# A change to a kernel

A Trainium2 kernel in Tile for eight cores. Each change is traced through the code before it is run; then its result is given, and at the end why.

## The inputs

From the reference program:

~~~python
D_MODEL = 1024
BATCH = 1
SEQ = 512
DEPTH = 1
CHUNK = 64
LEFT_CHUNKS = 8
BAND = LEFT_CHUNKS + 1
EPS = 1e-5
D_FF = 2816
SSD_HEADS = 16
SSD_HEAD_DIM = 64
SSD_INNER = SSD_HEADS * SSD_HEAD_DIM
SSD_GROUPS = 2
SSD_STATE = 128
CONV_WIDTH = 4
CONV_DIM = SSD_INNER + 2 * SSD_GROUPS * SSD_STATE
ATT_HEADS = 8
ATT_HEAD_DIM = 64
ATT_INNER = ATT_HEADS * ATT_HEAD_DIM
MAX_REL = 256
MIX_WIDTH = SSD_INNER + ATT_INNER
PROJ_DIM = SSD_INNER + CONV_DIM + SSD_HEADS + 3 * ATT_INNER
kernel_name = "hybrid_ssd_chunkattn_macaron_block"
_drawn_inputs = setup_float32
def setup_float32(seed: int = 0) -> dict:
    key = jax.random.key(0)
    ks = jax.random.split(key, 24)
    def nrm(k, shape, scale):
        return jax.random.normal(k, shape, jnp.float32) * scale
    def gain(k, n):
        return 1.0 + nrm(k, (DEPTH, n), 0.02)
    u = jax.random.uniform(ks[10], (DEPTH, SSD_HEADS), jnp.float32)
    dt0 = jnp.exp(u * (np.log(0.1) - np.log(0.001)) + np.log(0.001))
    dt_bias = dt0 + jnp.log(-jnp.expm1(-dt0))
    a_log = jnp.log(jax.random.uniform(ks[11], (DEPTH, SSD_HEADS), jnp.float32, 1.0, 16.0))
    return {
        "x": nrm(ks[0], (BATCH, SEQ, D_MODEL), 1.0),
        "ffn1_norm": gain(ks[1], D_MODEL),
        "ffn1_w_gate": nrm(ks[2], (DEPTH, D_MODEL, D_FF), D_MODEL ** -0.5),
        "ffn1_w_up": nrm(ks[3], (DEPTH, D_MODEL, D_FF), D_MODEL ** -0.5),
        "ffn1_w_down": nrm(ks[4], (DEPTH, D_FF, D_MODEL), D_FF ** -0.5),
        "mix_norm": gain(ks[5], D_MODEL),
        "w_in": nrm(ks[6], (DEPTH, D_MODEL, PROJ_DIM), D_MODEL ** -0.5),
        "conv_w": nrm(ks[7], (DEPTH, CONV_WIDTH, CONV_DIM), CONV_WIDTH ** -0.5),
        "conv_b": nrm(ks[8], (DEPTH, CONV_DIM), 0.02),
        "dt_bias": dt_bias,
        "a_log": a_log,
        "d_skip": 1.0 + nrm(ks[12], (DEPTH, SSD_HEADS), 0.1),
        "ssd_norm": gain(ks[13], SSD_INNER),
        "rel_bias": nrm(ks[14], (DEPTH, ATT_HEADS, 2 * MAX_REL + 1), 0.1),
        "w_out": nrm(ks[15], (DEPTH, MIX_WIDTH, D_MODEL), MIX_WIDTH ** -0.5),
        "ffn2_norm": gain(ks[16], D_MODEL),
        "ffn2_w_gate": nrm(ks[17], (DEPTH, D_MODEL, D_FF), D_MODEL ** -0.5),
        "ffn2_w_up": nrm(ks[18], (DEPTH, D_MODEL, D_FF), D_MODEL ** -0.5),
        "ffn2_w_down": nrm(ks[19], (DEPTH, D_FF, D_MODEL), D_FF ** -0.5),
        "final_norm": 1.0 + nrm(ks[20], (D_MODEL,), 0.02),
    }
def setup_float32(seed=0):
    import zlib
    import numpy as np
    out = dict(_drawn_inputs(seed))
    spreads = {}
    factors = {'ffn1_norm': 5.128,
     'mix_norm': 2.827,
     'conv_b': 13.781,
     'ssd_norm': 25.174,
     'rel_bias': 24.893,
     'ffn2_norm': 22.628,
     'final_norm': 25.744,
     'd_skip': 36.316}
    for name, (base, spread) in spreads.items():
        noise = np.random.default_rng([zlib.crc32(name.encode()), seed]).standard_normal(out[name].shape)
        drawn = base * np.exp(spread * noise) if base else spread * noise
        out[name] = __import__('jax').numpy.asarray(drawn.astype(out[name].dtype))
    for name, factor in factors.items():
        out[name] = (out[name] * factor).astype(out[name].dtype)
    return out
def setup_inputs():
    return {k: jnp.asarray(v).astype(jnp.bfloat16) for k, v in setup_float32(0).items()}
~~~

## The kernel

This version passes the check below.

~~~python
from concourse import mybir, bass
BF = mybir.dt.bfloat16
F32 = mybir.dt.float32
ALU = mybir.AluOpType
ACT = mybir.ActivationFunctionType
AX = mybir.AxisListType
D = 1024
SEQ = 512
FF = 2816
FPC = FF // 8
MT = [(0, 128), (128, 128), (256, 96)]
PROJ = 4112
EPS = 1e-5
NEG = -1e30
T, To, C, J, W = 256, 32, 4, 2, 256
ALL8 = [list(range(8))]
def input_shard_spec():
    core = ("core_a", "core_b", "hbm")
    return {
        "ffn1_w_gate": (None, None, core),
        "ffn1_w_down": (None, core, None),
        "ffn1_w_up": (None, None, core),
        "ffn2_w_gate": (None, None, core),
        "ffn2_w_up": (None, None, core),
    }
class K:
    def __init__(self, tc, ins, outs):
        self.tc, self.nc, self.ins, self.out = tc, tc.nc, ins, outs[0]
        self.table = None
    def sb(self, shape, dt, name):
        return self.cp.tile(shape, dt, name=name)
    def masks(self):
        nc = self.nc
        g = nc.gpsimd
        def fill_where(t, n, expr_base, cm, step, op, fill):
            g.affine_select(
                out=t, in_=t, pattern=[[step, n]], compare_op=op, fill=fill, base=expr_base, channel_multiplier=cm
            )
        self.identf = self.sb([128, 128], F32, "identf")
        g.memset(self.identf[:], 0.0)
        fill_where(self.identf[:], 128, 0, 1, -1, ALU.not_equal, 1.0)
        self.ident = self.sb([128, 128], BF, "ident")
        self.flip = self.sb([128, 128], BF, "flip")
        g.memset(self.flip[:], 0.0)
        fill_where(self.flip[:], 128, -127, 1, 1, ALU.not_equal, 1.0)
        self.tri = self.sb([128, 128], F32, "tri")
        g.memset(self.tri[:], 1.0)
        fill_where(self.tri[:], 128, 0, -1, 1, ALU.is_ge, 0.0)
        self.ones = self.sb([128, 128], F32, "ones")
        g.memset(self.ones[:], 1.0)
        self.onesr = self.sb([1, T], BF, "onesr")
        g.memset(self.onesr[:], 1.0)
        self.onesb = self.sb([128, 128], BF, "onesb")
        g.memset(self.onesb[:], 1.0)
        self.ntri = self.sb([128, 128], F32, "ntri")
        g.memset(self.ntri[:], 1.0)
        fill_where(self.ntri[:], 128, -1, 1, -1, ALU.is_ge, 0.0)
        self.maskn = self.sb([128, 128], F32, "maskn")
        g.memset(self.maskn[:], 0.0)
        fill_where(self.maskn[:], 128, 0, -1, 1, ALU.is_ge, NEG)
        self.mhalf = self.sb([128, 1], F32, "mhalf")
        g.memset(self.mhalf[:], -0.5)
        for n_tok in (To,):
            c = self.sb([128, 128], F32, "comb")
            g.memset(c[:], 0.0)
            n = 128 // n_tok
            for k in range(-(n - 1), n):
                fill_where(c[:], 128, k * n_tok, 1, -1, ALU.not_equal, 1.0)
            self.comb = c
    def load_early(self):
        nc, ins = self.nc, self.ins
        sp, ac = nc.sync, nc.scalar
        self.switch("silu_and_others")
        self.spid = spid = sp.partition_id()
        apid = ac.partition_id()
        self.paced = []
        self.wo = self.sb([128, 8, D], BF, "wo")
        self.x64 = self.sb([64, D], BF, "x64")
        sp.dma_start(out=self.x64[0:32, :], in_=ins["x"][0, bass.ds(spid * To, To), :])
        ac.dma_start(out=self.x64[32:64, :], in_=ins["x"][0, bass.ds(T + apid * To, To), :])
        self.nrows = self.sb([32, 128], BF, "nrows")
        self.crows = self.sb([12, 128], BF, "crows")
        self.cbrow = self.sb([1, 384], BF, "cbrow")
        for i, n in enumerate(("ffn1_norm", "mix_norm", "ffn2_norm", "ssd_norm")):
            ac.dma_start(out=self.nrows[8 * i : 8 * i + 8, :], in_=ins[n][0, :].rearrange("(k p) -> k p", p=128))
        self.wgu = [self.sb([128, 2, 4, FPC], BF, f"gu{q}") for q in range(2)]
        self.load_gu("ffn1")
    def load_small(self):
        nc, ins, sp, pid = self.nc, self.ins, self.nc.sync, self.spid
        offs = [pid * 128, 1024 + (pid // 4) * 128, 1280 + (pid // 4) * 128]
        for i, o in enumerate(offs):
            sp.dma_start(out=self.crows[4 * i : 4 + 4 * i, :], in_=ins["conv_w"][0, :, bass.ds(o, 128)])
            sp.dma_start(
                out=self.cbrow[:, 128 * i : 128 * i + 128], in_=ins["conv_b"][0, bass.ds(o, 128)].unsqueeze(0)
            )
        self.hd = self.sb([128, 8], BF, "hd")
        sp.dma_start(out=self.hd[:, 0:2], in_=ins["dt_bias"][0:1, bass.ds(pid * 2, 2)].to_broadcast([128, 2]))
        sp.dma_start(out=self.hd[:, 2:4], in_=ins["a_log"][0:1, bass.ds(pid * 2, 2)].to_broadcast([128, 2]))
        for h in range(2):
            sp.dma_start(
                out=self.hd[h * 64 : (h + 1) * 64, 4:5],
                in_=ins["d_skip"][0:1, bass.ds(pid * 2 + h, 1)].to_broadcast([64, 1]),
            )
        self.er = self.sb([1, 640], BF, "ext_row")
        sp.dma_start(out=self.er[:, 0:384], in_=ins["rel_bias"][0, bass.ds(pid, 1), 129:513])
    def load_toe(self):
        self.toe = self.sb([128, 512], BF, "toe")
        a = self.ext[0:1, 0:512]
        self.nc.gpsimd.dma_start(out=self.toe[:], in_=bass.AP(a.tensor, a.offset, [[1, 128], [1, 512]]))
    def wdma(self, out, in_):
        d = self.nc.sync.dma_start(out=out, in_=in_)
        self.paced.append(d)
        if len(self.paced) > 2:
            self.tc.add_manual_dep(
                d.ins,
                self.paced[-3].ins.name,
                mybir.DependencyInfo(mybir.DependencyClass.Sync, mybir.DependencyReason.DATA),
                reason="pacing",
            )
    def load_gu(self, f):
        for q in range(2):
            for j, n in enumerate(("gate", "up")):
                w = self.ins[f"{f}_w_{n}"][0, q * 512 : (q + 1) * 512, :].rearrange("(k p) c -> p k c", p=128)
                if f == "ffn1":
                    self.paced.append(self.nc.sync.dma_start(out=self.wgu[q][:, j], in_=w))
                else:
                    self.wdma(out=self.wgu[q][:, j], in_=w)
    def load_down1(self):
        self.wd1 = []
        for m, (o, n) in enumerate(MT):
            t = self.sb([n, D], BF, f"wd1{m}")
            self.wdma(out=t[:], in_=self.ins["ffn1_w_down"][0, o : o + n, :])
            self.wd1.append(t)
    def load_down2(self):
        w = self.ins["ffn2_w_down"][0].rearrange("(r f) d -> f r d", r=8)
        self.wd2 = []
        for m, (o, n) in enumerate(MT):
            t = self.sb([n, 8, D], BF, f"wd2{m}")
            for h in range(8):
                self.wdma(out=t[:, h, :], in_=w[o : o + n, h, :])
            self.wd2.append(t)
    def load_win(self):
        sp, p = self.nc.sync, self.spid
        w = self.ins["w_in"][0].rearrange("(k p) c -> p k c", p=128)
        specs = [
            ("vd", [(0, 2576 + 1024 + p * 64, 64), (64, 2560 + p * 2, 2)], 66),
            ("qk", [(0, 2576 + p * 64, 64), (64, 2576 + 512 + p * 64, 64)], 128),
            ("B", [(0, 2048 + (p // 4) * 128, 128)], 128),
            ("C", [(0, 2304 + (p // 4) * 128, 128)], 128),
            ("x", [(0, 1024 + p * 128, 128)], 128),
            ("z", [(0, p * 128, 128)], 128),
        ]
        self.win = {}
        for n, parts, width in specs:
            t = self.sb([128, 8, width], BF, f"win_{n}")
            for o, off, cnt in parts:
                self.wdma(out=t[:, :, o : o + cnt], in_=w[:, :, bass.ds(off, cnt)])
            self.win[n] = t
    def load_late(self):
        ins = self.ins
        self.woa = self.sb([128, 4, D], BF, "woa")
        for r in range(8):
            self.wdma(out=self.wo[:, r, :], in_=ins["w_out"][0, 128 * r : 128 * r + 128, :])
        for r in range(4):
            self.wdma(out=self.woa[:, r, :], in_=ins["w_out"][0, 1024 + 128 * r : 1152 + 128 * r, :])
    def load_final(self):
        self.fnw = self.sb([128, W], BF, "fnw")
        for c in range(C):
            self.wdma(
                out=self.fnw[c * To : (c + 1) * To, :],
                in_=self.ins["final_norm"][c * W : (c + 1) * W].unsqueeze(0).to_broadcast([To, W]),
            )
    def switch(self, name):
        if self.table != name:
            self.nc.scalar.preload_act_table_set(name)
            self.table = name
    def silu(self, *a, **k):
        self.switch("silu_and_others")
        self.nc.scalar.activation(*a, ACT.Silu, **k)
    def tanh(self, out, in_, **k):
        if self.table not in ("silu_and_others", "exp_and_others"):
            self.switch("exp_and_others")
        self.nc.scalar.activation(out, in_, ACT.Tanh, **k)
    def half_silu(self, out, p, scale):
        th = self.wp.tile([128, T], F32, name="th")
        self.tanh(th[:], p, scale=scale)
        self.nc.vector.scalar_tensor_tensor(out, th[:], 1.0, p, ALU.add, ALU.mult)
    def explog(self, out, in_, f, **k):
        if f == ACT.Ln:
            self.switch("natural_log_exp_and_others")
        elif self.table not in ("natural_log_exp_and_others", "exp_and_others"):
            self.switch("exp_and_others")
        self.nc.scalar.activation(out, in_, f, **k)
    def next_sem(self):
        s = self.cc.sems[self.semi]
        self.semi += 1
        return s
    def send(self, dst, src, **pat):
        sem = self.next_sem()
        inc = self.cc.remote_dma_broadcast_einops(dst, src, remote_sem=sem, **pat)
        self.cc.wait_inc(sem, inc, acquire=[dst])
    def gather(self, dst, src):
        self.send(dst[:], src[:], repeat="R p f -> S p R f")
    def scatter(self, dst, src):
        self.send(dst[:], src[:], rearrange="R p S f -> S p R f")
    def rstd(self, ms_psum, n, tag):
        nc = self.nc
        ms = self.wp.tile([128, 1], F32, name=f"ms{tag}")
        nc.vector.tensor_scalar(ms[:n], ms_psum, 1.0 / D, EPS, ALU.mult, ALU.add)
        r = self.wp.tile([128, 1], F32, name=f"rstd{tag}")
        nc.gpsimd.tensor_tensor(r[:n], ms[:n], self.mhalf[:n], ALU.pow)
        return r
    def start(self, gs):
        nc = self.nc
        self.vec = self.sb([128, 44], F32, "vec")
        g = gs[0]
        junk = self.wo[0:64, 0, :]
        ss = self.wp.tile([64, 1], F32, name="ss64")
        nc.scalar.activation(junk, self.x64[:], ACT.Square, accum_out=ss[:])
        px = g.tp()
        for k in range(8):
            nc.tensor.transpose(px[:, k * 64 : (k + 1) * 64], self.x64[:, k * 128 : (k + 1) * 128], self.ident[0:64, 0:64])
        r = self.rstd(ss[:], 64, "s")
        xn = self.wo[0:64, 1, :]
        nc.vector.tensor_scalar(xn, self.x64[:], r[0:64, 0:1], None, ALU.mult)
        pv = gs[1].tp()
        nc.tensor.transpose(pv[:, 0:32], self.nrows[:], self.ident[0:32, 0:32])
        nc.vector.tensor_copy(self.vec[:, 0:32], pv[:, 0:32])
        pt = gs[1].tp()
        for k in range(8):
            nc.tensor.transpose(pt[:, k * 64 : (k + 1) * 64], xn[:, k * 128 : (k + 1) * 128], self.ident[0:64, 0:64])
        def pick(p, i):
            v = p[:, 0:512].rearrange("p (c j t) -> p j c t", c=C, j=J)
            return v[:, :, :, i * To : (i + 1) * To]
        for i, g in enumerate(gs):
            hs = self.xp.tile([128, W], BF, name=f"hs{g.gi}")
            nc.vector.tensor_tensor(hs[:].rearrange("p (j c t) -> p j c t", j=J, c=C), pick(pt, i), g.wcols(0), ALU.mult)
            self.gather(g.ha, hs)
        for i, g in enumerate(gs):
            g.xT = self.xp.tile([128, W], BF, name=f"xT{g.gi}")
            nc.vector.tensor_copy(g.xT[:].rearrange("p (j c t) -> p j c t", j=J, c=C), pick(px, i))
    def prep(self, g):
        nc = self.nc
        pv = g.tp()
        nc.tensor.transpose(pv[:, 0:12], self.crows[:], self.ident[0:12, 0:12])
        nc.vector.tensor_copy(self.vec[:, 32:44], pv[:, 0:12])
        nc.vector.tensor_scalar(self.cbrow[:], self.cbrow[:], 0.5, None, ALU.mult)
        self.cdiag = self.sb([128, 12, 128], BF, "cdiag")
        for i in range(12):
            nc.vector.tensor_scalar(self.cdiag[:, i, :], self.ident[:], self.vec[:, 32 + i : 33 + i], 0.5, ALU.mult, ALU.mult)
        self.dsk = self.sb([128, 1], F32, "dsk")
        nc.vector.tensor_copy(self.dsk[:], self.hd[:, 4:5])
        self.dtb = self.sb([128, 2], F32, "dtb")
        nc.vector.tensor_copy(self.dtb[:], self.hd[:, 0:2])
        er = self.er
        ef = self.sb([1, 1], F32, "ext_last")
        nc.vector.tensor_copy(ef[:], er[:, 383:384])
        nc.vector.tensor_scalar(er[:, 384:640], er[:, 384:640], ef[:, 0:1], None, ALU.add)
        self.ext = nc.dram_tensor("ext_bias", [1, 640], BF)
        nc.gpsimd.dma_start(out=self.ext[:, :], in_=er[:])
    def prep_bias(self, g):
        nc = self.nc
        bb = g.mm()
        for d in range(4):
            nc.tensor.matmul(
                bb[:, (3 - d) * 128 : (4 - d) * 128],
                lhsT=self.toe[:, d * 128 : (d + 1) * 128],
                rhs=self.flip[:],
                start=True,
                stop=True,
            )
        self.bb = self.sb([128, 512], F32, "bb")
        nc.scalar.copy(self.bb[:], bb[:])
        nc.vector.memset(self.bb[0:64, 448:512], NEG)
    def run(self):
        tc, nc = self.tc, self.nc
        E = mybir.EngineType
        with (
            tc.sbuf_pool(name="const", bufs=1) as self.cp,
            tc.sbuf_pool(name="xchg", bufs=1) as self.xp,
            tc.sbuf_pool(name="work", bufs=2) as self.wp,
            tc.psum_pool(name="pmm", bufs=4) as self.pmm,
            tc.psum_pool(name="pone", bufs=1) as self.pone,
        ):
            gs = [Group(self, gi) for gi in range(2)]
            self.semi = 0
            with tc.collective(
                replica_groups=ALL8, shared_outs=[t[:] for g in gs for t in g.shared], sems=24
            ) as self.cc:
                with tc.manual_schedule(engines={E.PE, E.DVE, E.Activation, E.Pool}):
                    self.load_early()
                    self.wrm = self.sb([128, 512], BF, "wrm")
                    nc.vector.memset(self.wrm[:], 0.0)
                    self.masks()
                    nc.vector.tensor_copy(self.ident[:], self.identf[:])
                    for n, shape, dt in (
                        ("dt", [128, 4, 2], F32),
                        ("da", [128, 4, 2], F32),
                        ("v", [128, 4, 2, 64], BF),
                        ("qT", [64, SEQ], BF),
                        ("kT", [64, SEQ], BF),
                        ("BT", [128, SEQ], BF),
                        ("CT", [128, SEQ], BF),
                        ("sT", [128, SEQ], BF),
                        ("xdt", [128, 4, 128], BF),
                    ):
                        setattr(self, n, self.sb(shape, dt, n))
                    self.pre = {n: self.sb([128, 3 + SEQ], BF, f"pre_{n}") for n in "BCx"}
                    self.load_small()
                    self.load_down1()
                    self.load_win()
                    self.start(gs)
                    self.load_late()
                    for n in "BCx":
                        nc.vector.memset(self.pre[n][:, 0:3], 0.0)
                    nc.vector.memset(self.er[:, 384:640], 0.0)
                    A, B = gs
                    self.script(A, B)
    def warm(self, g, n):
        p = g.acc()
        for i in range(n):
            self.nc.tensor.matmul(p[:], lhsT=self.wrm[:, 0:128], rhs=self.wrm[:], start=True, stop=True)
    def script(self, A, B):
        self.warm(A, 9)
        for m in range(3):
            A.up(m)
        B.up(0)
        A.down1(0)
        A.down1(1)
        B.up(1)
        self.prep(A)
        B.up(2)
        self.load_toe()
        A.sum1()
        A.nrm()
        B.down1(0)
        A.nrm2()
        B.down1(1)
        A.nrm3()
        self.load_gu("ffn2")
        self.load_down2()
        self.load_final()
        self.prep_bias(B)
        A.rows()
        self.switch("natural_log_exp_and_others")
        A.vd()
        A.proj("B")
        A.dtc()
        A.qk()
        B.sum1()
        B.nrm()
        A.proj("C")
        A.proj("x")
        B.nrm2()
        A.cum()
        B.nrm3()
        A.scores(0)
        A.decay()
        A.scores(1)
        A.conv("B", 1)
        A.conv("C", 2)
        A.conv("x", 0)
        A.z()
        self.switch("natural_log_exp_and_others")
        B.rows()
        B.vd()
        A.cb(0)
        B.proj("B")
        A.pv(0)
        B.qk()
        A.xtok()
        A.cb(1)
        B.dtc()
        A.pv(1)
        A.yd()
        A.yout()
        A.att()
        B.proj("C")
        B.cum()
        B.proj("x")
        A.oy()
        B.decay()
        A.oa()
        B.scores(0)
        A.o3()
        B.scores(1)
        A.o4()
        self.switch("silu_and_others")
        B.conv("B", 1)
        B.conv("C", 2)
        B.conv("x", 0)
        B.pv(0)
        B.z()
        B.pv(1)
        B.cb(0)
        A.up(0, True)
        B.cb(1)
        B.att()
        B.xtok()
        B.cb(2)
        B.cb(3)
        B.yd()
        B.yout()
        A.up(1, True)
        B.oa()
        A.up(2, True)
        B.oy()
        A.down2(0)
        B.o3()
        A.down2(1)
        B.o4()
        A.down2(2)
        A.x3()
        B.up(0, True)
        A.f1()
        B.up(1, True)
        A.f2()
        B.up(2, True)
        A.store()
        B.down2(0)
        B.down2(1)
        B.down2(2)
        B.x3()
        B.f1()
        B.f2()
        B.store()
class Group:
    def __init__(self, k, gi):
        self.k, self.nc, self.gi = k, k.nc, gi
        self.xa = None
        self.t0 = gi * T
        self.tt0 = gi * 2
        self.cols = slice(gi * T, gi * T + T)
        x = lambda shape, n: k.xp.tile(shape, BF, name=f"{n}{gi}")
        self.ha = x([128, 8, W], "ha")
        self.pr = [x([128, 8, 4 * To], f"pr{h}_") for h in range(2)]
        self.gr = [x([n, 8, To], f"gr{m}_") for m, (o, n) in enumerate(MT)]
        self.ar = x([128, 8, To], "ar")
        self.yr = x([128, 8, To], "yr")
        self.shared = [self.ha, *self.pr, *self.gr, self.ar, self.yr]
    def mm(self):
        return self.k.pmm.tile([128, 512], F32, name="mm")
    def acc(self):
        return self.k.pone.tile([128, 512], F32, name=f"acc{self.gi}")
    def tp(self):
        return self.k.pone.tile([128, 1024], BF, name=f"tp{self.gi}")
    def xt(self, shape, dt, name):
        return self.k.xp.tile(shape, dt, name=f"{name}{self.gi}")
    def w(self, shape, dt, name):
        return self.k.wp.tile(shape, dt, name=name)
    def wcols(self, o):
        v = self.k.vec[:, o : o + 8].rearrange("p (c j) -> p j c", c=C)
        return v.unsqueeze(3).to_broadcast([128, J, C, To])
    def kts(self):
        for j in range(J):
            for c in range(C):
                o = (j * C + c) * To
                yield c * J + j, self.ha[:, :, o : o + To]
    def up(self, m, second=False):
        k, nc = self.k, self.nc
        o, n = MT[m]
        p = self.mm()
        for which in range(2):
            for i, (kt, rhs) in enumerate(self.kts()):
                nc.tensor.matmul(
                    p[:n, which * T : (which + 1) * T],
                    lhsT=k.wgu[kt // 4][:, which, kt % 4, o : o + n],
                    rhs=rhs,
                    start=(i == 0),
                    stop=(i == 7),
                )
        s = self.w([128, T], BF, "silu")
        k.silu(s[:n], p[:n, 0:T])
        gt = self.xt([n, 8, To], BF, f"gt{m}_")
        nc.vector.tensor_tensor(gt[:].rearrange("p s t -> p (s t)"), s[:n], p[:n, T : 2 * T], ALU.mult)
        if m == 0:
            self.gt = []
        self.gt.append(gt)
        if second:
            k.scatter(self.gr[m], gt)
    def down1(self, half):
        k, nc = self.k, self.nc
        order = [c * J + j for j in range(J) for c in range(C)]
        pt = k.xp.tile([128, 8, 4, To], BF, name=f"part{half}")
        for pair in range(2):
            ps = self.mm()
            for i in range(2):
                kt = order[4 * half + 2 * pair + i]
                for m in range(3):
                    nc.tensor.matmul(
                        ps[:, i * T : (i + 1) * T],
                        lhsT=k.wd1[m][:, kt * 128 : (kt + 1) * 128],
                        rhs=self.gt[m][:].rearrange("p s t -> p (s t)"),
                        start=(m == 0),
                        stop=(m == 2),
                    )
            dst = pt[:, :, 2 * pair : 2 * pair + 2, :].rearrange("p s k t -> p k s t")
            src = ps[:, 0 : 2 * T].rearrange("p (k s t) -> p k s t", k=2, s=8)
            if pair == 0:
                nc.vector.tensor_copy(dst, src)
            else:
                nc.scalar.copy(dst, src)
        k.send(self.pr[half][:], pt[:].rearrange("p s k t -> p s (k t)"), rearrange="R p S f -> S p R f")
    def sum1(self):
        k, nc = self.k, self.nc
        self.x1T = self.xt([128, W], F32, "x1T")
        sm = self.mm()
        for half in range(2):
            cs = slice(half * 128, (half + 1) * 128)
            for r in range(8):
                nc.tensor.matmul(sm[:, cs], lhsT=k.ident[:], rhs=self.pr[half][:, r, :], start=(r == 0), stop=(r == 7))
        nc.vector.scalar_tensor_tensor(self.x1T[:], sm[:, 0:W], 0.5, self.xT[:], ALU.mult, ALU.add)
    def nrm(self):
        nc = self.nc
        self.sq = self.w([128, 8, To], BF, "nsq")
        nc.scalar.activation(self.sq[:].rearrange("p k t -> p (k t)"), self.x1T[:], ACT.Square)
        self.xw = self.w([128, J, C, To], BF, "xw")
        v = self.x1T[:].rearrange("p (j c t) -> p j c t", j=J, c=C)
        nc.vector.tensor_tensor(self.xw[:], v, self.wcols(8), ALU.mult)
    def nrm2(self):
        k, nc = self.k, self.nc
        p = self.mm()
        for i in range(8):
            nc.tensor.matmul(p[0:To, 0:1], lhsT=self.sq[:, i, :], rhs=k.onesb[:, 0:1], start=(i == 0), stop=(i == 7))
        r = k.rstd(p[0:To, 0:1], To, "n")
        self.dgn = self.w([To, To], F32, "ndg")
        nc.vector.tensor_scalar(self.dgn[:], k.identf[0:To, 0:To], r[0:To, 0:1], None, ALU.mult)
    def nrm3(self):
        k, nc = self.k, self.nc
        r = self.mm()
        nc.tensor.matmul(r[:, 0:To], lhsT=k.ones[0:To, :], rhs=self.dgn[:], start=True, stop=True)
        hs = self.xt([128, W], BF, "hs")
        nc.vector.tensor_tensor(
            hs[:].rearrange("p (k t) -> p k t", k=8),
            self.xw[:].rearrange("p j c t -> p (j c) t"),
            r[:, 0:To].unsqueeze(1).to_broadcast([128, 8, To]),
            ALU.mult,
        )
        k.gather(self.ha, hs)
    def rows(self):
        k, nc = self.k, self.nc
        p = self.mm()
        for j in range(J):
            nc.tensor.transpose(p[:, j * 128 : (j + 1) * 128], self.x1T[:, j * 128 : (j + 1) * 128], k.identf[:])
        self.x1 = self.xt([128, W], F32, "x1")
        nc.scalar.copy(self.x1[:], p[:, 0:W])
    def project(self, n):
        p = self.mm()
        for i, (kt, rhs) in enumerate(self.kts()):
            self.nc.tensor.matmul(p[:, 0:T], lhsT=self.k.win[n][:, kt, :], rhs=rhs, start=(i == 0), stop=(i == 7))
        return p
    def vd(self):
        k, nc, tt = self.k, self.nc, self.tt0
        p = self.mm()
        for i in range(2):
            for n, (kt, rhs) in enumerate(self.kts()):
                for c in range(C):
                    nc.tensor.matmul(
                        p[c * To : (c + 1) * To, i * 66 : (i + 1) * 66],
                        lhsT=rhs[:, i * C + c, :],
                        rhs=k.win["vd"][:, kt, :],
                        start=(n == 0),
                        stop=(n == 7),
                        skip_group_check=True,
                    )
        self.pvd = p[:, 0:132].rearrange("p (n c) -> p n c", c=66)
    def dtc(self):
        k, nc, tt, pv = self.k, self.nc, self.tt0, self.pvd
        if self.gi == 0:
            k.an = k.sb([128, 2], F32, "an")
            k.explog(k.an[:], k.hd[:, 2:4], ACT.Exp)
            nc.vector.tensor_scalar(k.an[:], k.an[:], -1.0, None, ALU.mult)
        sh = [128, 2, 2]
        bc = lambda t: t[:].unsqueeze(1).to_broadcast(sh)
        u, ab, ex, ln, mx = (self.w(sh, F32, n) for n in ("dt_u", "dt_ab", "dt_ex", "dt_ln", "dt_mx"))
        self.dt = k.dt[:, tt : tt + 2, :]
        da = k.da[:, tt : tt + 2, :]
        nc.vector.tensor_tensor(u[:], pv[:, :, 64:66], bc(k.dtb), ALU.add)
        nc.vector.scalar_tensor_tensor(ab[:], u[:], -1.0, u[:], ALU.mult, ALU.max)
        k.explog(ex[:], ab[:], ACT.Exp, scale=-1.0)
        k.explog(ln[:], ex[:], ACT.Ln, bias=1.0)
        nc.vector.tensor_scalar(mx[:], u[:], 0.0, None, ALU.max)
        nc.vector.tensor_copy(k.v[:, tt : tt + 2], pv[:, :, 0:64].unsqueeze(2).to_broadcast([128, 2, 2, 64]))
        nc.vector.tensor_tensor(self.dt, mx[:], ln[:], ALU.add)
        nc.vector.tensor_tensor(da, self.dt, bc(k.an), ALU.mult)
        self.dab = self.w([128, 2, 2, 128], F32, "dab")
        nc.vector.tensor_copy(self.dab[:], da.unsqueeze(3).to_broadcast([128, 2, 2, 128]))
    def qk(self):
        k, nc = self.k, self.nc
        p = self.project("qk")
        nc.scalar.mul(k.qT[:, self.cols], p[0:64, 0:T], 0.125)
        nc.scalar.copy(k.kT[:, self.cols], p[64:128, 0:T])
    def cum(self):
        k, nc, tt = self.k, self.nc, self.tt0
        pc = self.mm()
        for st in range(tt + 2):
            js = range(tt, st + 1) if st >= tt else range(st, tt)
            edge = k.tri if st >= tt else k.ntri
            for j in js:
                nc.tensor.matmul(
                    pc[:, 2 * st : 2 * st + 2],
                    lhsT=(edge if j == st else k.ones)[:],
                    rhs=k.da[:, j, :],
                    start=(j == js[0]),
                    stop=(j == js[-1]),
                )
        self.nb = self.w([128, 4, 2], F32, "nb")
        pv = pc[:, 0:8].rearrange("p (n h) -> p n h", h=2)
        if tt:
            nc.vector.tensor_copy(self.nb[:, 0:tt], pv[:, 0:tt])
        nc.vector.tensor_scalar(self.nb[:, tt : tt + 2], pv[:, tt : tt + 2], -1.0, None, ALU.mult)
        pr = self.acc()
        for h in range(2):
            for i in range(2):
                for j in range(i + 1):
                    nc.tensor.matmul(
                        pr[:, h * T + i * 128 : h * T + (i + 1) * 128],
                        lhsT=self.dab[:, j, h, :],
                        rhs=(k.tri if j == i else k.ones)[:],
                        start=(j == 0),
                        stop=(j == i),
                    )
        self.prh = pr[:].rearrange("p (h l) -> p h l", h=2)
    def decay(self):
        k, nc, tt = self.k, self.nc, self.tt0
        dg = self.w([128, 2, 2, 128], F32, "dg")
        for i in range(2):
            nc.vector.tensor_tensor(
                dg[:, :, i, :],
                self.prh[:, :, i * 128 : (i + 1) * 128],
                k.maskn[:].unsqueeze(1).to_broadcast([128, 2, 128]),
                ALU.add,
            )
        self.E = []
        for st in range(tt + 2):
            l0 = max(0, (st - tt) * 128)
            N = T - l0
            e = self.w([128, 2, N], BF, f"E{st}")
            for h in range(2):
                bias = self.nb[:, st, h : h + 1]
                d = 0
                if st >= tt:
                    d = 128
                    k.explog(e[:, h, 0:128], dg[:, h, st - tt, :], ACT.Exp, bias=bias)
                if N > d:
                    k.explog(e[:, h, d:N], self.prh[:, h, l0 + d : T], ACT.Exp, bias=bias)
            self.E.append((e, l0, N))
    def scores(self, i):
        k, nc = self.k, self.nc
        qt = self.tt0 + i
        N = (qt + 1) * 128
        sc = self.mm()
        nc.tensor.matmul(sc[:, :N], lhsT=k.qT[:, qt * 128 : (qt + 1) * 128], rhs=k.kT[:, 0:N], start=True, stop=True)
        s = self.w([128, 512], F32, "att_s")
        mx = self.w([128, 1], F32, "att_mx")
        nc.vector.tensor_tensor(s[:, :N], sc[:, :N], k.bb[:, 512 - N : 512], ALU.add)
        nc.vector.tensor_reduce(mx[:], s[:, :N], axis=AX.X, op=ALU.max, negate=True)
        pr = self.w([128, 512], BF, "att_p")
        sm = self.w([128, 1], F32, "att_sum")
        k.explog(pr[:, :N], s[:, :N], ACT.Exp, bias=mx[:, 0:1], accum_out=sm[:])
        if i == 0:
            self.at = []
        self.at.append((pr, sm))
    def pv(self, i):
        k, nc = self.k, self.nc
        qt = self.tt0 + i
        N = (qt + 1) * 128
        pr, sm = self.at[i]
        rc = self.w([128, 1], F32, "att_rc")
        nc.vector.reciprocal(rc[:], sm[:])
        nc.vector.tensor_scalar(pr[:, :N], pr[:, :N], rc[:, 0:1], None, ALU.mult)
        pt = self.tp()
        for j in range(qt + 1):
            nc.tensor.transpose(pt[:, j * 128 : (j + 1) * 128], pr[:, j * 128 : (j + 1) * 128], k.ident[:])
        pT = self.w([128, 512], BF, "att_pT")
        nc.vector.tensor_copy(pT[:, :N], pt[:, :N])
        self.at[i] = pT
    def att(self):
        k, nc = self.k, self.nc
        po = self.acc()
        for i in range(2):
            qt = self.tt0 + i
            for j in range(qt + 1):
                nc.tensor.matmul(
                    po[:, i * 128 : (i + 1) * 128],
                    lhsT=k.v[:, j].rearrange("p e d -> p (e d)"),
                    rhs=self.at[i][:, j * 128 : (j + 1) * 128],
                    start=(j == 0),
                    stop=(j == qt),
                )
        at = self.xt([128, 8, To], BF, "at")
        nc.scalar.copy(at[:].rearrange("p s t -> p (s t)"), po[:, 0:T])
        k.scatter(self.ar, at)
    def proj(self, n):
        p = self.project(n)
        dst = self.k.pre[n][:, 3 + self.t0 : 3 + self.t0 + T]
        if n == "C":
            self.nc.vector.tensor_copy(dst, p[:, 0:T])
        else:
            self.nc.scalar.copy(dst, p[:, 0:T])
    def conv(self, n, ci):
        k, nc = self.k, self.nc
        q = self.mm()
        for i in range(4):
            nc.tensor.matmul(
                q[:, 0:T],
                lhsT=k.cdiag[:, 4 * ci + i, :],
                rhs=k.pre[n][:, self.t0 + i : self.t0 + i + T],
                start=(i == 0),
                stop=False,
            )
        nc.tensor.matmul(
            q[:, 0:T], lhsT=k.cbrow[:, ci * 128 : ci * 128 + 128], rhs=k.onesr[:], start=False, stop=True
        )
        dst = {"B": k.BT, "C": k.CT, "x": k.sT}[n]
        k.half_silu(dst[:, self.cols], q[:, 0:T], 1.0)
    def z(self):
        p = self.project("z")
        self.zs = self.w([128, T], BF, "zs")
        self.k.half_silu(self.zs[:], p[:, 0:T], 0.5)
    def xtok(self):
        k, nc, tt = self.k, self.nc, self.tt0
        pt = self.tp()
        for i in range(2):
            o = self.t0 + i * 128
            nc.tensor.transpose(pt[:, i * 128 : (i + 1) * 128], k.sT[:, o : o + 128], k.ident[:])
        nc.vector.tensor_tensor(
            k.xdt[:, tt : tt + 2].rearrange("p n (h d) -> p n h d", h=2),
            pt[:, 0:T].rearrange("p (n h d) -> p n h d", n=2, h=2),
            self.dt.unsqueeze(3).to_broadcast([128, 2, 2, 64]),
            ALU.mult,
        )
    def cb(self, st):
        k, nc = self.k, self.nc
        e, l0, N = self.E[st]
        p = self.mm()
        nc.tensor.matmul(
            p[:, :N],
            lhsT=k.BT[:, st * 128 : (st + 1) * 128],
            rhs=k.CT[:, self.t0 + l0 : self.t0 + T],
            start=True,
            stop=True,
        )
        nc.vector.tensor_tensor(e[:], e[:], p[:, :N].unsqueeze(1).to_broadcast([128, 2, N]), ALU.mult)
    def yd(self):
        k, nc = self.k, self.nc
        self.py = self.acc()
        for st, (m, l0, N) in enumerate(self.E):
            for h in range(2):
                nc.tensor.matmul(
                    self.py[h * 64 : (h + 1) * 64, l0:T],
                    lhsT=k.xdt[:, st, h * 64 : (h + 1) * 64],
                    rhs=m[:, h, :],
                    start=(st == 0),
                    stop=True,
                    skip_group_check=True,
                )
    def yout(self):
        k, nc = self.k, self.nc
        y = self.w([128, T], BF, "y")
        nc.vector.scalar_tensor_tensor(y[:], k.sT[:, self.cols], k.dsk[:, 0:1], self.py[:, 0:T], ALU.mult, ALU.add)
        yz = self.xt([128, 8, To], BF, "yz")
        nc.vector.scalar_tensor_tensor(yz[:].rearrange("p s t -> p (s t)"), y[:], 0.5, self.zs[:], ALU.mult, ALU.mult)
        k.scatter(self.yr, yz)
    def quads(self, acc, lhsT, rhs, first, last):
        for c in range(C):
            self.nc.tensor.matmul(
                acc[c * To : (c + 1) * To, 0 : rhs(c).shape[-1]],
                lhsT=lhsT,
                rhs=rhs(c),
                start=first,
                stop=last,
                skip_group_check=True,
            )
    def oy(self):
        k, nc = self.k, self.nc
        sq = self.w([128, 8, To], BF, "sq")
        nc.vector.tensor_tensor(sq[:], self.yr[:], self.yr[:], ALU.mult)
        yw = self.w([128, 8, To], BF, "yw")
        nc.vector.tensor_tensor(yw[:], self.yr[:], k.vec[:, 24:32].unsqueeze(2).to_broadcast([128, 8, To]), ALU.mult)
        ss = self.mm()
        for r in range(8):
            self.quads(ss, sq[:, r, :], lambda c: k.onesb[:, 0:1], r == 0, r == 7)
        rs = k.rstd(ss[:, 0:1], 128, "y")
        py = self.acc()
        for r in range(8):
            self.quads(py, yw[:, r, :], lambda c: k.wo[:, r, c * W : (c + 1) * W], r == 0, r == 7)
        src, dst = self.part()
        nc.vector.scalar_tensor_tensor(dst[:], py[:, :W], rs[:, 0:1], src[:], ALU.mult, ALU.add)
        if dst is not self.xa:
            self.stat(dst)
    def oa(self):
        k, nc = self.k, self.nc
        ap = self.w([128, 4, To], BF, "ap")
        for e in range(2):
            rows = slice(64 * e, 64 * e + 64)
            nc.vector.tensor_copy(ap[rows], self.ar[rows].rearrange("p (i e) t -> p e i t", e=2)[:, e])
        pa = self.acc()
        for i in range(4):
            self.quads(pa, ap[:, i, :], lambda c: k.woa[:, i, c * W : (c + 1) * W], i == 0, i == 3)
        src, dst = self.part()
        nc.vector.tensor_tensor(dst[:], pa[:, :W], src[:], ALU.add)
        if dst is not self.xa:
            self.stat(dst)
    def part(self):
        if self.xa is None:
            self.xa = self.w([128, W], F32, "xa")
            return self.x1, self.xa
        self.x2 = self.xt([128, W], F32, "x2")
        return self.xa, self.x2
    def stat(self, x):
        junk = self.w([128, W], BF, "junk")
        self.ss = self.w([128, 1], F32, "ss")
        self.nc.scalar.activation(junk[:], x[:], ACT.Square, accum_out=self.ss[:])
    def stat2(self, tag):
        p = self.mm()
        self.nc.tensor.matmul(p[:, 0:1], lhsT=self.k.comb[:], rhs=self.ss[:], start=True, stop=True)
        return self.k.rstd(p[:, 0:1], 128, tag)
    def o3(self):
        r = self.stat2("o")
        self.xn = self.w([128, W], BF, "xn")
        self.nc.vector.tensor_scalar(self.xn[:], self.x2[:], r[:, 0:1], None, ALU.mult)
    def o4(self):
        k, nc = self.k, self.nc
        pt = self.tp()
        for j in range(J):
            nc.tensor.transpose(pt[:, j * 128 : (j + 1) * 128], self.xn[:, j * 128 : (j + 1) * 128], k.ident[:])
        hs = self.xt([128, W], BF, "hs")
        nc.vector.tensor_tensor(
            hs[:].rearrange("p (j c t) -> p j c t", j=J, c=C),
            pt[:, 0:W].rearrange("p (j c t) -> p j c t", j=J, c=C),
            self.wcols(16),
            ALU.mult,
        )
        k.gather(self.ha, hs)
    def down2(self, m):
        k = self.k
        if m == 0:
            self.a2 = self.acc()
        for r in range(8):
            self.quads(
                self.a2,
                self.gr[m][:, r, :],
                lambda c: k.wd2[m][:, r, c * W : (c + 1) * W],
                m == 0 and r == 0,
                m == 2 and r == 7,
            )
    def x3(self):
        self.x3t = self.xt([128, W], F32, "x1")
        self.nc.vector.scalar_tensor_tensor(self.x3t[:], self.a2[:, :W], 0.5, self.x2[:], ALU.mult, ALU.add)
        self.stat(self.x3t)
    def f1(self):
        self.rf = self.stat2("f")
    def f2(self):
        fo = self.xt([128, W], BF, "fo")
        self.nc.vector.scalar_tensor_tensor(fo[:], self.x3t[:], self.rf[:, 0:1], self.k.fnw[:], ALU.mult, ALU.mult)
        self.k.gather(self.ha, fo)
    def store(self):
        k = self.k
        o = k.out[0, self.t0 : self.t0 + T, :].rearrange("(r t) d -> t r d", t=To)
        for c in range(C):
            (k.nc.sync if c % 2 == 0 or self.gi == 0 else k.nc.scalar).dma_start(
                out=o[:, :, c * W : (c + 1) * W], in_=self.ha[c * To : (c + 1) * To, :, :]
            )
def kernel(tc, ins, outs):
    K(tc, ins, outs).run()
~~~

## The check

Each version is built for the chip and then run in the instruction-level simulator with its race detector on. The run must end, and the outputs must be finite and agree with the reference within bounds. A version can fail by a data race, a semaphore race, a deadlock, NaN or inf, wrong values, a read of memory that it has not written, or a refusal by the build. The simulator fills memory that was never written with NaN and refuses most reads of bytes that still belong to an earlier tile. Tile gives a tile its slot at its first write; tiles of one tag take their slots in the order in which the code first writes them, while other ready work may be reordered; a deadlock over slots is found when the kernel is built.

## Change 1, to the kernel above

~~~diff
--- before.py
+++ after.py
@@ -316,12 +316,12 @@
                     nc.vector.memset(self.er[:, 384:640], 0.0)
                     A, B = gs
                     self.script(A, B)
-    def warm(self, g, n):
-        p = g.acc()
+    def warm(self, n):
         for i in range(n):
-            self.nc.tensor.matmul(p[:], lhsT=self.wrm[:, 0:128], rhs=self.wrm[:], start=True, stop=True)
+            self.nc.tensor.matmul(self.wps[:], lhsT=self.wrm[:, 0:128], rhs=self.wrm[:], start=True, stop=True)
     def script(self, A, B):
-        self.warm(A, 9)
+        self.wps = self.pone.tile([128, 512], F32, name="wps")
+        self.warm(9)
         for m in range(3):
             A.up(m)
         B.up(0)
@@ -342,6 +342,7 @@
         self.load_final()
         self.prep_bias(B)
         A.rows()
+        self.warm(6)
         self.switch("natural_log_exp_and_others")
         A.vd()
         A.proj("B")
@@ -356,13 +357,16 @@
         B.nrm3()
         A.scores(0)
         A.decay()
+        self.warm(6)
         A.scores(1)
         A.conv("B", 1)
         A.conv("C", 2)
         A.conv("x", 0)
+        self.warm(3)
         A.z()
         self.switch("natural_log_exp_and_others")
         B.rows()
+        self.warm(8)
         B.vd()
         A.cb(0)
         B.proj("B")
@@ -371,39 +375,42 @@
         A.xtok()
         A.cb(1)
         B.dtc()
+        B.proj("C")
         A.pv(1)
         A.yd()
         A.yout()
         A.att()
-        B.proj("C")
+        B.proj("x")
         B.cum()
-        B.proj("x")
+        B.decay()
         A.oy()
-        B.decay()
         A.oa()
         B.scores(0)
         A.o3()
+        self.warm(4)
         B.scores(1)
         A.o4()
         self.switch("silu_and_others")
         B.conv("B", 1)
         B.conv("C", 2)
         B.conv("x", 0)
+        self.warm(6)
         B.pv(0)
         B.z()
+        A.up(0, True)
         B.pv(1)
         B.cb(0)
-        A.up(0, True)
         B.cb(1)
         B.att()
         B.xtok()
         B.cb(2)
         B.cb(3)
+        A.up(1, True)
         B.yd()
         B.yout()
-        A.up(1, True)
         B.oa()
         A.up(2, True)
+        self.warm(6)
         B.oy()
         A.down2(0)
         B.o3()
@@ -443,7 +450,7 @@
     def acc(self):
         return self.k.pone.tile([128, 512], F32, name=f"acc{self.gi}")
     def tp(self):
-        return self.k.pone.tile([128, 1024], BF, name=f"tp{self.gi}")
+        return self.k.pone.tile([128, 1024], BF, name="tp")
     def xt(self, shape, dt, name):
         return self.k.xp.tile(shape, dt, name=f"{name}{self.gi}")
     def w(self, shape, dt, name):
~~~

### Trace

1. The hunks in order.
 - `warm` loses its group argument and writes `self.wps` instead of a fresh `g.acc()`.
 - `script` allocates `wps` in `pone` (`[128, 512]` F32, one bank, tag `wps`) and calls `warm(9)`.
 - `warm(6)` is added after `A.rows()`, `warm(6)` before `A.scores(1)`, `warm(3)` before `A.z()`, and `warm(8)` after `B.rows()`.
 - `B.proj("C")`, `B.proj("x")`, `B.cum` and `B.decay` move earlier, and `warm(4)` is added before `B.scores(1)`.
 - `warm(6)` follows `B.conv("x", 0)`. `A.up(0, True)` moves before `B.pv(1)`, and `A.up(1, True)` before `B.yd`. `warm(6)` is added before `B.oy`.
 - `tp()` drops the group from its tag, so `tp0` and `tp1` become one tag `tp` in a pool of `bufs=1`.

2. PSUM total. `pmm` has one tag `mm` with `bufs=4`, which is 4 banks. `pone` held `acc0`, `acc1`, `tp0`, `tp1`; it now holds `acc0`, `acc1`, `tp`, `wps`. Each is `512*4 = 2048` or `1024*2 = 2048` bytes, exactly one bank. The sum is 8 banks in both versions, and the Trainium skill gives 8 banks of 2 KiB per partition. Space is not the fault.

3. `wps` operands. `lhsT=self.wrm[:, 0:128]` and `rhs=self.wrm[:]` are BF in SBUF, written by `nc.vector.memset(self.wrm[:], 0.0)` before `script` starts. The output is 512 F32 columns, within one bank. Every matmul has `start=True, stop=True`, so nothing stale is accumulated, and nothing reads `wps`. Its only writer is PE, from one full-array tile position, so its bank meets no second engine. These matmuls are legal.

4. The merged `tp` tag: which tiles of it live together? With one slot, a later tile's first write needs the earlier tile's last reader to have finished. Most uses finish at once:
 - `pv(i)` writes `pt`, and `nc.vector.tensor_copy(pT[:, :N], pt[:, :N])` follows in the same method.
 - `xtok` and `o4` each end with the one DVE read of `pt`.
 - `prep` copies `pv[:, 0:12]` right after its transpose.
 
 These form a chain in which each release precedes the next first write in program order. `start` remains.

5. `start`, in code order. `px = g.tp()` with `g = gs[0]`, then eight transposes into `px[:, k * 64 : (k + 1) * 64]`, `k` = 0 to 7, columns 0 to 511. The first, `k=0`, takes the only `tp` slot. Next come `rstd` and `xn`, which do not read `px`. Then `pv = gs[1].tp()` and `nc.tensor.transpose(pv[:, 0:32], ...)`. Before the change this was tag `tp1`, a different bank from `px` in `tp0`. Now it is tag `tp`, whose slot `px` owns.

6. Is `px` already finished at that point? Its readers are in the last loop of `start`: `nc.vector.tensor_copy(g.xT[:]..., pick(px, i))` for `i=0` and `i=1`. Both are written after the `pv` copy and after the loop that reads `pt`. So `px` is live across `pv` and `pt`, and three tiles want one slot.

7. The orders that result:
 - PE: `px` transposes, `pv` transpose, eight `pt` transposes.
 - DVE: `tensor_scalar` in `rstd`, `xn`, `tensor_copy(self.vec[:, 0:32], pv[:, 0:32])`, `hs` for group 0 from `pick(pt, 0)`, `hs` for group 1 from `pick(pt, 1)`, `xT0` from `px`, `xT1` from `px`.
 
 The `pv` transpose waits for `px` to be released, which needs `xT1` on DVE. In DVE order `xT1` stands behind the `vec` copy, which needs the `pv` transpose. That is a cycle: `pv` transpose → `xT1` → `vec` copy → `pv` transpose.

8. Can DVE run `xT0` and `xT1` ahead of the `vec` copy and so break the cycle? They depend on `px` only, so data would allow it. But `start` is traced inside `with tc.manual_schedule(engines={E.PE, E.DVE, E.Activation, E.Pool}):`, which names DVE and PE among the engines with hand-set order. On its face this keeps the written order on DVE. The body of `manual_schedule` is not printed. At run time, too, the Trainium skill makes the VectorE queue strict FIFO, so the hardware will not overtake. If the builder did reorder, the cycle would vanish, since `pv` and `pt` follow each other cleanly: the `vec` copy ends `pv` before `pt` needs the slot.

9. Moved blocks, briefly. `B.vd` holds an `mm` bank in `pvd` until `B.dtc`. `A.cb(0)`, `B.proj("B")`, `B.qk` and `A.cb(1)` use the others, each drained in its own method, and no new user falls between. `B.proj("C")` comes after `B.dtc`. `B.cum` takes `acc1` and holds it as `prh` until `B.decay`; `A.oy` and `A.oa` use `acc0`, and the next `acc1` is `B.att`, later.

10. `B.decay` earlier: tags `E0` and `E1` have two buffers from `work`, so A's and B's tiles fit, and A's are last read in `A.yd`, which stands before it. `dg`, `nb` and `dab` also have two buffers. `B.cum` reads `k.da`, written by `B.dtc` earlier. `B.proj("x")` writes columns from `3 + 256` of `pre["x"]`; `A.conv("x", 0)` has already read up to column 258.

11. `A.up(0, True)` reads `A.ha` after `A.o4`'s gather, which still precedes it. `gt0_` of A was last read in `A.down1`, long before. `A.up(1)` and `A.up(2)` follow in the same relative order. The table is already `silu_and_others` from `self.switch`, and `tanh` accepts it.

12. Semaphores: sends number 2 (start) + 4 (down1) + 2 (nrm3) + 2 (att) + 2 (yout) + 2 (o4) + 6 (up) + 2 (f2) = 22, under `sems=24`. Each send takes its own index, and the changed order is identical on all cores. No new sharing.

13. Weighing. The moved blocks, the warm matmuls and the semaphores close. The tag merge leaves `px` live across `pv` and `pt` with one slot, and the fixed DVE order puts the freeing reads behind a read of the blocked tile. This is met in `start`, before any changed line of `script`, and does not depend on timing. The forecast is a deadlock over the `tp` slot, found when the kernel is built; the remaining doubt is whether the unseen scheduler keeps the written DVE order.

Verdict before the run: it deadlocks (chance of passing: 5 in 100).

### Result

The version deadlocked.

~~~text
concourse.bass_interp.DeadlockException: Deadlock detected!
Tile tp_270 (needed by I-271, InstMatmult from kernel.py::227) is waiting for a slot of tag 'tp' (without tag= or offset=, a tile's tag is its name) of pool 'pone' (bufs=1); all of that tag's slots are held by tp_256.
If the tiles on a line above must be live at the same time, raise bufs= for their tag or give some of them another tag.
Core 0, ins I-272, InstTensorCopy from kernel.py::228 deadlocked waiting for instruction I-271, InstMatmult from kernel.py::227 to complete in instruction I-272
Core 0, ins I-274, InstMatmult from kernel.py::231 deadlocked waiting for instruction I-271, InstMatmult from kernel.py::227 to start in instruction I-274
Core 0, ins I-275, InstMatmult from kernel.py::231 deadlocked waiting for instruction I-274, InstMatmult from kernel.py::231 to start in instruction I-275
Core 0, ins I-275, InstMatmult from kernel.py::231 deadlocked waiting for instruction I-271, InstMatmult from kernel.py::227 to start in instruction I-275
Core 0, ins I-276, InstMatmult from kernel.py::231 deadlocked waiting for instruction I-274, InstMatmult from kernel.py::231 to start in instruction I-276
Core 0, ins I-277, InstMatmult from kernel.py::231 deadlocked waiting for instruction I-271, InstMatmult from kernels/tile
~~~

## Trying a fix

Steps 5 to 7 found this fault: tp_256 is `px`, tp_270 is `pv`, I-271 is the `pv` transpose, and I-272 is the `vec` copy that waits on it. A repair must let `px` end before `pv` begins; moving the two `xT` copies up keeps the merged tag.

~~~diff
--- before.py
+++ after.py
@@ -221,4 +221,10 @@
         for k in range(8):
             nc.tensor.transpose(px[:, k * 64 : (k + 1) * 64], self.x64[:, k * 128 : (k + 1) * 128], self.ident[0:64, 0:64])
+        def pick(p, i):
+            v = p[:, 0:512].rearrange("p (c j t) -> p j c t", c=C, j=J)
+            return v[:, :, :, i * To : (i + 1) * To]
+        for i, g in enumerate(gs):
+            g.xT = self.xp.tile([128, W], BF, name=f"xT{g.gi}")
+            nc.vector.tensor_copy(g.xT[:].rearrange("p (j c t) -> p j c t", j=J, c=C), pick(px, i))
         r = self.rstd(ss[:], 64, "s")
         xn = self.wo[0:64, 1, :]
@@ -230,14 +236,8 @@
         for k in range(8):
             nc.tensor.transpose(pt[:, k * 64 : (k + 1) * 64], xn[:, k * 128 : (k + 1) * 128], self.ident[0:64, 0:64])
-        def pick(p, i):
-            v = p[:, 0:512].rearrange("p (c j t) -> p j c t", c=C, j=J)
-            return v[:, :, :, i * To : (i + 1) * To]
         for i, g in enumerate(gs):
             hs = self.xp.tile([128, W], BF, name=f"hs{g.gi}")
             nc.vector.tensor_tensor(hs[:].rearrange("p (j c t) -> p j c t", j=J, c=C), pick(pt, i), g.wcols(0), ALU.mult)
             self.gather(g.ha, hs)
-        for i, g in enumerate(gs):
-            g.xT = self.xp.tile([128, W], BF, name=f"xT{g.gi}")
-            nc.vector.tensor_copy(g.xT[:].rearrange("p (j c t) -> p j c t", j=J, c=C), pick(px, i))
     def prep(self, g):
         nc = self.nc
~~~

The `xT` copies need only `px`, so its slot is freed before the `pv` transpose; the `vec` copy then frees it for `pt`, whose readers are the two `hs` products. Later `tp` tiles are each drained in their own method. PSUM stays at 8 banks and the arithmetic is unchanged. The risk left is a fault in the moved calls of `script` that the deadlock hid; steps 9 to 12 hold, so a pass is likely. Chance of passing: 91 in 100.

The patched version passed the check.

The run confirms that `start` and the moved and added calls of `script` pass together; the patched version was not run on a chip, and no run tested one hunk alone. The patch cures the fault for the check and keeps the merged `tp` tag. It gives up an overlap: the `pv` transpose now waits for both `xT` copies, which also stand ahead of `rstd` and the gathers. The sentence before the patch that a repair must let `px` end before `pv` begins is too strict: by the code, giving `px` a `pmm` slot also breaks the cycle, and that was not run. A `pmm` slot for `pv` alone would not, because the `pt` transposes would still wait for `px`, whose last reader `xT1` stands on DVE behind the `hs` products that read `pt`.

## Why change 1 failed

The deciding rule comes from the message and the code: a tag with one slot cannot hold two tiles that must be live together, and a reader that would free the slot cannot stand, on an engine of fixed order, behind an instruction that waits for it. In the kernel before the change `tp0` and `tp1` were separate slots, so the late readers of `px` held up neither `pv` nor `pt`.

On a chip. The build stops while the instructions are being ordered, so no program exists and nothing reaches a chip.

The trace in hindsight. The forecast was right, and its cause is the real one. Steps 5 to 7 decided it.

One false statement: step 1 says "`B.proj("C")`, `B.proj("x")`, `B.cum` and `B.decay` move earlier". `B.cum()` is an unmoved context line between `A.att()` and `A.oy()`; it now follows `B.proj("x")` where it followed `B.proj("C")`. The other three do move earlier.

Step 8 rested on the unprinted body of `manual_schedule`. The deadlock settles that doubt: DVE kept the written order. The pass of the patched version bears out steps 9 to 12 on the moved blocks and the sends. Recounts agree: 8 PSUM banks, 22 sends.

To carry over. When a change merges tile tags in a `bufs=1` pool, list for each tile its first write and last reader in written order, and look for another tile of the merged tag first written between them. That write waits for the last reader; it deadlocks if the reader in turn depends on that write, for instance by standing, on an engine of fixed order, behind an instruction that waits for it.
